# A change to a kernel

A Trainium2 kernel in Tile. Each change is traced through the code before it is run; then its result is given, and at the end why.

## The inputs

From the reference program:

~~~python
D_MODEL = 1024
BATCH = 1
SEQ = 2048
DEPTH = 1
N_MIXERS = 2
N_HEADS = 16
HEAD_DIM = D_MODEL // N_HEADS
KV_LATENT = D_MODEL // 4
IDX_HEADS = 8
IDX_DIM = 64
TOPK_MAX = 256
Q_BLOCK = 128
POOL_WINDOWS = (2, 4, 8, 16)
POOL_GROUPS = len(POOL_WINDOWS)
POOL_GROUP_DIM = D_MODEL // POOL_GROUPS
D_FF = -(-(8 * D_MODEL) // (3 * 256)) * 256
Q_COLS = N_HEADS * HEAD_DIM
QIDX_COLS = IDX_HEADS * IDX_DIM
A_IN_DIM = Q_COLS + KV_LATENT + QIDX_COLS + IDX_DIM + IDX_HEADS
N_A_LAYERS = (DEPTH + N_MIXERS - 1) // N_MIXERS
N_B_LAYERS = DEPTH // N_MIXERS
DEEPNORM_ALPHA = (2 * DEPTH) ** 0.25
DEEPNORM_BETA = (8 * DEPTH) ** -0.25
LN_EPS = 1e-5
RMS_EPS = 1e-6
kernel_name = 'hybrid_dsa_pool_deepnorm'
_drawn_inputs = setup_inputs
def setup_inputs(seed: int = 0) -> dict:
    key = jax.random.key(seed)
    ks = jax.random.split(key, 17)
    nrm = jax.random.normal
    f32 = jnp.float32
    d = D_MODEL
    return {
        'x': nrm(ks[0], (BATCH, SEQ, d), f32),
        'a_w_in': nrm(ks[1], (N_A_LAYERS, d, A_IN_DIM), f32) * d ** -0.5,
        'a_w_uk': nrm(ks[2], (N_A_LAYERS, N_HEADS, KV_LATENT, HEAD_DIM), f32) * KV_LATENT ** -0.5,
        'a_w_uv': nrm(ks[3], (N_A_LAYERS, N_HEADS, KV_LATENT, HEAD_DIM), f32) * KV_LATENT ** -0.5,
        'a_kv_norm_g': 1.0 + 0.02 * nrm(ks[4], (N_A_LAYERS, KV_LATENT), f32),
        'a_w_o': nrm(ks[5], (N_A_LAYERS, Q_COLS, d), f32) * (Q_COLS ** -0.5) * DEEPNORM_BETA,
        'b_w_in': nrm(ks[6], (N_B_LAYERS, d, d), f32) * d ** -0.5,
        'b_w_grp': nrm(ks[7], (N_B_LAYERS, POOL_GROUPS, POOL_GROUP_DIM, POOL_GROUP_DIM), f32) * POOL_GROUP_DIM ** -0.5,
        'b_scale': 1.0 + 0.1 * nrm(ks[8], (N_B_LAYERS, d), f32),
        'b_w_o': nrm(ks[9], (N_B_LAYERS, d, d), f32) * (d ** -0.5) * DEEPNORM_BETA,
        'f_w_gu': nrm(ks[10], (DEPTH, d, 2 * D_FF), f32) * d ** -0.5,
        'f_w_down': nrm(ks[11], (DEPTH, D_FF, d), f32) * (D_FF ** -0.5) * DEEPNORM_BETA,
        'ln_mix_g': 1.0 + 0.02 * nrm(ks[12], (DEPTH, d), f32),
        'ln_mix_b': 0.02 * nrm(ks[13], (DEPTH, d), f32),
        'ln_ffn_g': 1.0 + 0.02 * nrm(ks[14], (DEPTH, d), f32),
        'ln_ffn_b': 0.02 * nrm(ks[15], (DEPTH, d), f32),
    }
def setup_inputs(seed=0):
    import zlib
    import numpy as np
    out = dict(_drawn_inputs(seed))
    spreads = {}
    factors = {'a_kv_norm_g': 8.0,
     'ln_mix_g': 2.771,
     'ln_ffn_g': 8.252,
     'ln_ffn_b': 8.229,
     'ln_mix_b': 6.164}
    for name, (base, spread) in spreads.items():
        noise = np.random.default_rng([zlib.crc32(name.encode()), seed]).standard_normal(out[name].shape)
        drawn = base * np.exp(spread * noise) if base else spread * noise
        out[name] = jnp.asarray(drawn.astype(out[name].dtype))
    for name, factor in factors.items():
        out[name] = (out[name] * factor).astype(out[name].dtype)
    return out
~~~

## The kernel

This version passes the check below. Parts that the changes do not touch are left out, as marked.

~~~python
import math
from contextlib import ExitStack
import numpy as np
import concourse.bass as bass
import concourse.tile as tile
from concourse import mybir
from concourse.masks import make_identity
F32 = mybir.dt.float32
F32R = mybir.dt.float32r
F16 = mybir.dt.float16
BF16 = mybir.dt.bfloat16
I32 = mybir.dt.int32
U16 = mybir.dt.uint16
AF = mybir.ActivationFunctionType
ALU = mybir.AluOpType
AX = mybir.AxisListType
PSUM = bass.MemoryType.PSUM
DRAM = bass.MemoryType.DRAM
P = 128
D = 1024
T = 2048
KT = D // P
H = 16
HD = 64
NPAIR = H // 2
C = 256
IH = 8
TOPK = 256
DFF = 2816
NFF = DFF // P
NB = T // P
QUART = 512
NQUART = T // QUART
BPQ = QUART // P
ALPHA = 2.0 ** 0.25
NEG = -1.0e30
OFF_Q, OFF_C, OFF_QI, OFF_KI, OFF_WI = 0, 1024, 1280, 1792, 1856
WCOLS = 1056
XB = 8
ORDER = [("w", 0), ("i", 0), ("h", 0), ("i", 1), ("i", 2), ("i", 3), ("h", 3), ("h", 2), ("h", 1)]
BITS = {0: [(2, 3)], 1: [(4, 5), (6, 7)], 2: [(8, 9), (10, 11)], 3: [(12, 13), (14, 15)]}
SIGNS = {0: [], 1: [], 2: [], 3: []}
def chunks(n):
    assert n <= 1024 and n != 640
    return [(0, n)] if n <= 512 else [(0, 512), (512, n - 512)]
def wide(n):
    if n == 640:
        c = 384
    elif n <= 1024:
        return [(0, n)]
    else:
        c = {1152: 768, 1280: 768, 1408: 896, 1536: 768, 1664: 768, 1792: 896}.get(n, 1024)
    return [(0, c), (c, n - c)]
def trunk(tc, x, w_in, w_uk, w_uv, kv_g, w_o, w_gu, w_down, lm_g, lm_b, lf_g, lf_b, out, stop=99):
    nc = tc.nc
    store = nc.scalar
    es = ExitStack()
    cst = es.enter_context(tc.tile_pool(name="cst", bufs=1))
    dram = es.enter_context(tc.tile_pool(name="dram", bufs=1, space=DRAM))
    class Banks:
        def __init__(self, name, **tags):
            self.tags = tags
            self.name = name
        def __enter__(self):
            self.cm = tc.tile_pool(name=self.name, bufs=1, space=PSUM, reuse_waits="tile")
            self.pool = self.cm.__enter__()
            return self
        def __exit__(self, *a):
            return self.cm.__exit__(*a)
        def __call__(self, tag):
            n, w = self.tags[tag]
            return self.pool.tile([P, 512 * w], F32, name=tag, tag=tag, bufs=n)
    ident = cst.tile([P, P], F32, name="ident")
    make_identity(nc, ident)
    phalf = cst.tile([P, 1], F32, name="phalf")
    nc.vector.memset(phalf, -0.5)
    one = cst.tile([P, 1], F32, name="one")
    nc.vector.memset(one, 1.0)
    qis = dram.tile([2, IH * HD, T], F32, name="qis")
    qs = dram.tile([NPAIR, 2, P, T], F32, name="qs")
    ks = dram.tile([NPAIR, 2, P, T], F32, name="ks")
    vs = dram.tile([T, D], F32, name="vs")
    os_ = dram.tile([NPAIR, 2, P, T], F32, name="os_")
    hs = dram.tile([T, D], F32, name="hs")
    wkv = dram.tile([4, 2, P, D], F32, name="wkv")
    xs = dram.tile([NQUART, KT, 2, P, QUART], F32, name="xs")
    def f(ap):
        return ap.bitcast(F32)
    def split_lo(lo, src, hi, eng=None):
        (eng or nc.vector).tensor_tensor(out=lo, in0=src, in1=f(hi), op=ALU.subtract)
    def rsqrt_small(pool, var, eps, scale, tag):
        v, y, t, z = (pool.tile([P, 1], F32, name=tag + c, tag=tag + c, bufs=3) for c in "vytz")
        nc.vector.tensor_scalar(out=v, in0=var, scalar1=scale, scalar2=eps, op0=ALU.mult, op1=ALU.add)
        nc.gpsimd.tensor_tensor(out=y, in0=v, in1=phalf, op=ALU.pow)
        nc.vector.tensor_tensor(out=t, in0=y, in1=y, op=ALU.mult)
        nc.vector.tensor_tensor(out=t, in0=t, in1=v, op=ALU.mult)
        nc.vector.tensor_scalar(out=t, in0=t, scalar1=-0.5, scalar2=1.5, op0=ALU.mult, op1=ALU.add)
        nc.vector.tensor_tensor(out=z, in0=t, in1=y, op=ALU.mult)
        return z
    def wview(t, dims):
        n = int(np.prod(dims))
        pat = {2: "p (a b) -> p a b", 3: "p (a b c) -> p a b c"}[len(dims)]
        return t[:, :n].rearrange(pat, **dict(zip("abc", dims)))
    def load_split(pool, tag, dims, loads, nraw=2, nsp=2, cols=WCOLS):
        raw = pool.tile([P, cols], F32, name=tag + "raw", tag=tag + "raw", bufs=nraw)
        hi = pool.tile([P, cols], F32R, name=tag + "hi", tag=tag + "hi", bufs=nsp)
        lo = pool.tile([P, cols], F32R, name=tag + "lo", tag=tag + "lo", bufs=nsp)
        n = int(np.prod(dims))
        for fn, src in loads:
            nc.sync.dma_start(out=fn(wview(raw, dims)), in_=src)
        nc.gpsimd.tensor_scalar(out=hi[:, :n], in0=raw[:, :n], scalar1=1.0, scalar2=1.0, op0=ALU.mult, op1=ALU.mult)
        split_lo(lo[:, :n], raw[:, :n], hi[:, :n], nc.gpsimd)
        return wview(hi, dims), wview(lo, dims)
    def transposed(pool, bk, tag, src, t0, bufs, natbufs=2, spill=None):
        his, los = [], []
        for kt in range(KT):
            xn = pool.tile([P, BPQ, P], F32, name=tag + "n", tag=tag + "n", bufs=natbufs)
            nc.sync.dma_start(out=xn, in_=src[t0:t0 + QUART, kt * P:(kt + 1) * P].rearrange("(a p) c -> p a c", p=P))
            tp = bk("tp")
            for a in range(BPQ):
                nc.tensor.transpose(tp[:, a * P:(a + 1) * P], xn[:, a, :], ident)
            hi = pool.tile([P, QUART], F32R, name=tag + "h", tag=tag + "h", bufs=bufs)
            lo = pool.tile([P, QUART], F32R, name=tag + "l", tag=tag + "l", bufs=bufs)
            nc.scalar.copy(hi, tp)
            split_lo(lo, tp, hi)
            if spill is not None:
                store.dma_start(out=spill[kt, 0], in_=f(hi))
                store.dma_start(out=spill[kt, 1], in_=f(lo))
            his.append(hi)
            los.append(lo)
        return his, los
    def reloaded(pool, tag, src, bufs):
        his, los = [], []
        for kt in range(KT):
            hi = pool.tile([P, QUART], F32R, name=tag + "h", tag=tag + "h", bufs=bufs)
            lo = pool.tile([P, QUART], F32R, name=tag + "l", tag=tag + "l", bufs=bufs)
            nc.sync.dma_start(out=f(hi), in_=src[kt, 0])
            nc.sync.dma_start(out=f(lo), in_=src[kt, 1])
            his.append(hi)
            los.append(lo)
        return his, los
    def mm3(o, terms):
        n = len(terms)
        for i, (lh, ll, rh, rl) in enumerate(terms):
            nc.tensor.matmul(o, lhsT=lh, rhs=rh, start=(i == 0), stop=False)
            nc.tensor.matmul(o, lhsT=lh, rhs=rl, start=False, stop=False)
            nc.tensor.matmul(o, lhsT=ll, rhs=rh, start=False, stop=(i == n - 1))
    w3 = w_in.rearrange("(kt p) c -> p kt c", p=P)
    def kv_weights(pp):
        for i, w in enumerate((w_uk, w_uv)):
            u3 = w.rearrange("h (kt p) d -> p kt h d", p=P)
            for g in range(2):
                wh, wl = load_split(pp, "w", (2, 8, HD), [(lambda v, k=k: v[:, k], u3[:, k, 8 * g:8 * g + 8, :]) for k in range(2)])
                store.dma_start(out=wkv[2 * i + g, 0], in_=f(wh).rearrange("p a b c -> p (a b c)"))
                store.dma_start(out=wkv[2 * i + g, 1], in_=f(wl).rearrange("p a b c -> p (a b c)"))
    def kv_load(pp, i):
        hi = pp.tile([P, WCOLS], F32R, name="whi", tag="whi", bufs=2)
        lo = pp.tile([P, WCOLS], F32R, name="wlo", tag="wlo", bufs=2)
        nc.sync.dma_start(out=f(hi)[:, :D], in_=wkv[i, 0])
        nc.sync.dma_start(out=f(lo)[:, :D], in_=wkv[i, 1])
        return wview(hi, (2, 8, HD)), wview(lo, (2, 8, HD))
    def evac(pp, o, scale, dst, tok):
        hi = pp.tile([P, QUART], F32R, name="evh", tag="evh", bufs=2)
        lo = pp.tile([P, QUART], F32R, name="evl", tag="evl", bufs=2)
        if scale == 1.0:
            nc.scalar.copy(hi, o)
            split_lo(lo, o, hi)
        else:
            nc.scalar.activation(hi, o, AF.Copy, scale=scale)
            nc.vector.scalar_tensor_tensor(lo, o, scale, f(hi), op0=ALU.mult, op1=ALU.subtract)
        store.dma_start(out=dst[0, :, tok], in_=f(hi))
        store.dma_start(out=dst[1, :, tok], in_=f(lo))
    def proj_tile(pp, bk, xx, loads):
        xh, xl = xx
        wh, wl = load_split(pp, "w", (KT, P), loads)
        o = bk("mm")
        mm3(o, [(wh[:, k, :], wl[:, k, :], xh[k], xl[k]) for k in range(KT)])
        return o
    def index_part(pp, bk, st, t):
        t0 = t * QUART
        tok = slice(t0, t0 + QUART)
        xx = transposed(pp, bk, "x", x, t0, XB, spill=xs[t] if t in (1, 2) else None)
        xh, xl = xx
        kst = st["kst"]
        kc = w3[:, :, OFF_KI:OFF_KI + HD]
        o = proj_tile(pp, bk, xx, [(lambda v: v[:, :, 0:HD], kc), (lambda v: v[:, :, HD:P], kc)])
        kh = pp.tile([P, QUART], F32R, name="kh", tag="evh", bufs=2)
        nc.scalar.copy(kh, o)
        nc.vector.tensor_copy(kst[0:HD, tok], f(kh)[0:HD])
        split_lo(kst[HD:P, tok], o[HD:P], kh[HD:P])
        for j in range(IH // 2):
            c0 = OFF_QI + j * P
            o = proj_tile(pp, bk, xx, [(lambda v: v, w3[:, :, c0:c0 + P])])
            evac(pp, o, 0.125, qis[:, j * P:(j + 1) * P], tok)
        halves = [load_split(pp, "w", (4, C + IH), [
            (lambda v: v[:, :, 0:C], w3[:, hf * 4:hf * 4 + 4, OFF_C:OFF_C + C]),
            (lambda v: v[:, :, C:C + IH], w3[:, hf * 4:hf * 4 + 4, OFF_WI:OFF_WI + IH])]) for hf in range(2)]
        cth = pp.tile([P, 2, QUART], F32R, name="cth")
        ctl = pp.tile([P, 2, QUART], F32R, name="ctl")
        st["ct"] = cth, ctl
        for a in range(BPQ):
            sl = slice(a * P, (a + 1) * P)
            cb = bk("mm")
            mm3(cb[:, :C + IH], [(xh[k][:, sl], xl[k][:, sl], halves[k // 4][0][:, k % 4, :], halves[k // 4][1][:, k % 4, :]) for k in range(KT)])
            wi = st["wi"][t * BPQ + a]
            nc.vector.tensor_scalar(out=wi, in0=cb[:, C:C + IH], scalar1=float(np.float32(IH ** -0.5)), scalar2=None, op0=ALU.mult)
            sq = pp.tile([P, C], F32, name="sq", tag="cn", bufs=2)
            ss = pp.tile([P, 1], F32, name="ss", tag="ss", bufs=4)
            nc.scalar.activation(sq, cb[:, :C], AF.Square, accum_out=ss)
            rs = rsqrt_small(pp, ss, 1e-6, 1.0 / C, "rms")
            cn = pp.tile([P, C], F32, name="cn", tag="cn", bufs=2)
            nc.vector.scalar_tensor_tensor(cn, cb[:, :C], rs, st["gb"], op0=ALU.mult, op1=ALU.mult)
            tp = bk("tp")
            for k in range(2):
                nc.tensor.transpose(tp[:, k * P:(k + 1) * P], cn[:, k * P:(k + 1) * P], ident)
            tv = tp[:, :2 * P].rearrange("p (k q) -> p k q", k=2)
            nc.scalar.copy(cth[:, :, sl], tv)
            split_lo(ctl[:, :, sl], tv, cth[:, :, sl])
        return xx
    def scores(pp, bk, st, b):
        q0 = b * P
        wi = st["wi"][b]
        for h in range(IH):
            if h % 4 == 0:
                qd = pp.tile([P, 2, 4, P], F32R, name="qd", tag="qd", bufs=2)
                for e in range(2):
                    for c in range(2):
                        nc.sync.dma_start(out=f(qd)[e * HD:(e + 1) * HD, c],
                                          in_=qis[c, h * HD:(h + 4) * HD, q0:q0 + P].rearrange("(h d) t -> d h t", d=HD))
            for (w0, wn) in wide((b + 1) * P):
                o = bk("sc")
                for (s0, n) in chunks(wn):
                    for c in range(2):
                        nc.tensor.matmul(o[:, s0:s0 + n], lhsT=qd[:, c, h % 4, :], rhs=st["kst"][:, w0 + s0:w0 + s0 + n], start=(c == 0), stop=(c == 1))
                rl = pp.tile([P, 1024], F32, name="rl", tag="rl", bufs=2)
                nc.scalar.activation(rl[:, :wn], o[:, :wn], AF.Relu)
                sv = S[b][:, w0:w0 + wn]
                if h == 0:
                    nc.vector.tensor_scalar(out=sv, in0=rl[:, :wn], scalar1=wi[:, 0:1], scalar2=None, op0=ALU.mult)
                else:
                    nc.vector.scalar_tensor_tensor(sv, rl[:, :wn], wi[:, h:h + 1], sv, op0=ALU.mult, op1=ALU.add)
        dg = S[b][:, q0:q0 + P]
        nc.gpsimd.affine_select(out=dg, in_=dg, pattern=[[-1, P]], compare_op=ALU.is_ge, fill=NEG, base=0, channel_multiplier=1)
    def heads_part(pp, bk, st, t, xx):
        t0 = t * QUART
        tok = slice(t0, t0 + QUART)
        if xx is None:
            xx = reloaded(pp, "x", xs[t], XB)
        for j in range(NPAIR):
            o = proj_tile(pp, bk, xx, [(lambda v: v, w3[:, :, j * P:(j + 1) * P])])
            evac(pp, o, 0.125, qs[j], tok)
    def kv_part(pp, bk, st, t):
        t0 = t * QUART
        tok = slice(t0, t0 + QUART)
        cth, ctl = st["ct"]
        for g in range(2):
            wh, wl = kv_load(pp, g)
            for jj in range(4):
                o = bk("mm")
                w2 = slice(2 * jj, 2 * jj + 2)
                mm3(o, [(wh[:, k, w2, :], wl[:, k, w2, :], cth[:, k, :], ctl[:, k, :]) for k in range(2)])
                evac(pp, o, 1.0, ks[4 * g + jj], tok)
        for g in range(2):
            wh, wl = kv_load(pp, 2 + g)
            for a in range(BPQ):
                sl = slice(a * P, (a + 1) * P)
                o = bk("mm")
                mm3(o, [(cth[:, k, sl], ctl[:, k, sl], wh[:, k, :, :], wl[:, k, :, :]) for k in range(2)])
                ve = pp.tile([P, 512], F32, name="ve", tag="evl", bufs=2)
                nc.scalar.copy(ve, o)
                store.dma_start(out=vs[t0 + a * P:t0 + (a + 1) * P, g * 512:(g + 1) * 512], in_=ve)
    def small(tk, tag, dt=F32, m=1, bufs=2):
        return tk.tile([P, m], dt, name=tag, tag=tag, bufs=bufs)
    def col(t, i):
        return t[:, i:i + 1]
    def topk_bits(tk, grp):
        n = len(grp)
        u = []
        for b in grp:
            L = (b + 1) * P
            v = tk.tile([P, T], BF16, name="v16", tag="v16", bufs=4)
            nc.scalar.copy(v[:, :L], S[b].bitcast(BF16).rearrange("p (l two) -> p l two", two=2)[:, :, 1])
            u.append(v)
        cnt = small(tk, "cnt", m=n)
        ft = tk.tile([P, T], F32, name="ft", tag="ft", bufs=1)
        def count(data, thr):
            for i, b in enumerate(grp):
                L = (b + 1) * P
                nc.vector.tensor_scalar(out=ft.bitcast(data[i].dtype)[:, :L], in0=data[i][:, :L], scalar1=col(thr, i), scalar2=None,
                                        op0=ALU.is_ge, op1=ALU.add, accum_out=col(cnt, i))
        cand, gb_, fc, base, top, ex, scl, inv = (small(tk, k, I32, n) for k in ("cand", "gbit", "fc", "base", "top", "ex", "scl", "inv"))
        zero, exf, cf, gf, thr = (small(tk, k, F32, n) for k in ("zero", "exf", "cf", "gf", "thr"))
        nc.vector.memset(zero, 0.0)
        count(u, zero)
        nc.vector.tensor_scalar(out=gb_, in0=cnt, scalar1=float(TOPK), scalar2=-1.0, op0=ALU.is_lt, op1=ALU.mult)
        nc.vector.tensor_scalar(out=cand, in0=gb_, scalar1=-65536, scalar2=1 << 30, op0=ALU.bitwise_and, op1=ALU.bitwise_xor)
        for bit in range(30, 15, -1):
            count(u, cand.bitcast(F32))
            nc.vector.tensor_scalar(out=gb_, in0=cnt, scalar1=float(TOPK), scalar2=float(1 << bit), op0=ALU.is_lt, op1=ALU.mult)
            nxt = (1 << (bit - 1)) if bit > 16 else 0
            nc.vector.scalar_tensor_tensor(cand, gb_, nxt, cand, op0=ALU.bitwise_xor, op1=ALU.bitwise_xor)
        nc.vector.tensor_scalar(out=fc, in0=cand, scalar1=31, scalar2=65535, op0=ALU.arith_shift_right, op1=ALU.bitwise_and)
        nc.vector.tensor_tensor(out=base, in0=cand, in1=fc, op=ALU.bitwise_or)
        nc.vector.tensor_scalar(out=top, in0=base, scalar1=65535, scalar2=None, op0=ALU.bitwise_xor)
        nc.vector.tensor_scalar(out=ex, in0=cand, scalar1=0x7f800000, scalar2=None, op0=ALU.bitwise_and)
        nc.vector.tensor_scalar(out=exf, in0=ex, scalar1=-1.0, scalar2=float(277 << 23), op0=ALU.mult, op1=ALU.add)
        nc.vector.tensor_scalar(out=scl, in0=exf, scalar1=float(253 << 23), scalar2=None, op0=ALU.min)
        nc.vector.tensor_scalar(out=inv, in0=scl, scalar1=-1.0, scalar2=float(254 << 23), op0=ALU.mult, op1=ALU.add)
        basef, sclf, invf, topf = (t.bitcast(F32) for t in (base, scl, inv, top))
        lo = []
        for i, b in enumerate(grp):
            L = (b + 1) * P
            nc.vector.tensor_scalar(out=ft[:, :L], in0=S[b], scalar1=col(basef, i), scalar2=col(topf, i), op0=ALU.max, op1=ALU.min)
            v = tk.tile([P, T], U16, name="u16", tag="v16", bufs=4)
            nc.vector.tensor_scalar(out=v[:, :L], in0=ft[:, :L], scalar1=col(basef, i), scalar2=col(sclf, i), op0=ALU.subtract, op1=ALU.mult)
            lo.append(v)
        nc.vector.memset(cf, 32768.0)
        for bit in range(15, -1, -1):
            count(lo, cf)
            nc.vector.tensor_scalar(out=gf, in0=cnt, scalar1=float(TOPK), scalar2=-float(1 << bit), op0=ALU.is_lt, op1=ALU.mult)
            nxt = float(1 << (bit - 1)) if bit > 0 else 0.0
            nc.vector.scalar_tensor_tensor(cf, gf, nxt, cf, op0=ALU.add, op1=ALU.add)
        nc.vector.tensor_tensor(out=thr, in0=cf, in1=invf, op=ALU.mult)
        nc.vector.tensor_tensor(out=thr, in0=thr, in1=basef, op=ALU.add)
        for i, b in enumerate(grp):
            select(tk, b, col(thr, i), ft)
    def topk_signs(tk, b):
        L = (b + 1) * P
        ps_ = tk.tile([P, T], BF16, name="sj", tag="v16", bufs=4)
        sm, g = small(tk, "ssum", bufs=4), small(tk, "sg", I32, bufs=4)
        nf = small(tk, "nf", I32, bufs=4)
        def signs(bias):
            nc.scalar.activation(ps_[:, :L], S[b], AF.Sign, bias=bias, accum_out=sm)
        lim = float(2 * TOPK - 1 - L)
        signs(0.0)
        nc.vector.tensor_scalar(out=g, in0=sm, scalar1=lim, scalar2=-1.0, op0=ALU.is_lt, op1=ALU.mult)
        nc.vector.tensor_scalar(out=nf, in0=g, scalar1=-(1 << 30), scalar2=None, op0=ALU.bitwise_xor)
        for bit in range(30, -1, -1):
            signs(nf.bitcast(F32))
            nc.vector.tensor_scalar(out=g, in0=sm, scalar1=lim, scalar2=float(1 << bit), op0=ALU.is_lt, op1=ALU.mult)
            nxt = (1 << (bit - 1)) if bit > 0 else 0
            nc.vector.scalar_tensor_tensor(nf, g, nxt, nf, op0=ALU.bitwise_xor, op1=ALU.bitwise_xor)
        ft = tk.tile([P, T], F32, name="ft", tag="ft", bufs=1)
        fb, sgn, lo, hi, lo2, thr = (small(tk, "t" + k, I32) for k in ("fb", "sgn", "lo", "hi", "lo2", "thr"))
        cnt, dg, lo1, c1, nc_ = (small(tk, "t" + k) for k in ("cnt", "dg", "lo1", "c1", "nc"))
        nc.vector.tensor_scalar(out=fb, in0=nf, scalar1=-(1 << 31), scalar2=None, op0=ALU.bitwise_xor)
        nc.vector.tensor_scalar(out=ft[:, :L], in0=S[b], scalar1=fb.bitcast(F32), scalar2=None, op0=ALU.is_gt, op1=ALU.add, accum_out=cnt)
        nc.vector.tensor_scalar(out=sgn, in0=fb, scalar1=31, scalar2=None, op0=ALU.arith_shift_right)
        nc.vector.tensor_scalar(out=dg, in0=sgn, scalar1=2.0, scalar2=1.0, op0=ALU.mult, op1=ALU.add)
        nc.vector.scalar_tensor_tensor(dg, cnt, float(TOPK), dg, op0=ALU.is_ge, op1=ALU.mult)
        nc.vector.tensor_scalar(out=lo, in0=fb, scalar1=65535, scalar2=None, op0=ALU.bitwise_and)
        nc.vector.tensor_scalar(out=hi, in0=fb, scalar1=-65536, scalar2=None, op0=ALU.bitwise_and)
        nc.vector.tensor_tensor(out=lo1, in0=lo, in1=dg, op=ALU.add)
        nc.vector.tensor_scalar(out=c1, in0=lo1, scalar1=65536.0, scalar2=None, op0=ALU.is_ge)
        nc.vector.scalar_tensor_tensor(nc_, lo1, 0.0, c1, op0=ALU.is_lt, op1=ALU.subtract)
        nc.vector.scalar_tensor_tensor(hi, nc_, -65536.0, hi, op0=ALU.mult, op1=ALU.add)
        nc.vector.tensor_copy(lo2, lo1)
        nc.vector.tensor_scalar(out=lo2, in0=lo2, scalar1=65535, scalar2=None, op0=ALU.bitwise_and)
        nc.vector.tensor_tensor(out=thr, in0=hi, in1=lo2, op=ALU.bitwise_or)
        select(tk, b, thr.bitcast(F32), ft)
    def select(tk, b, thr, ft):
        L = (b + 1) * P
        nthr, sgn, neq, r = (small(tk, "s" + k) for k in ("nthr", "sgn", "neq", "r"))
        nc.vector.tensor_scalar(out=nthr, in0=thr, scalar1=-1.0, scalar2=None, op0=ALU.mult)
        s = tk.tile([P, T], BF16, name="s", tag="v16", bufs=4)
        u = tk.tile([P, T], BF16, name="u", tag="v16", bufs=4)
        nc.scalar.activation(s[:, :L], S[b], AF.Sign, bias=nthr, accum_out=sgn)
        nc.scalar.activation(u[:, :L], s[:, :L], AF.Square, accum_out=neq)
        nc.vector.tensor_tensor(out=r, in0=sgn, in1=neq, op=ALU.add)
        nc.vector.tensor_scalar(out=r, in0=r, scalar1=0.5, scalar2=-float(TOPK), op0=ALU.mult, op1=ALU.add)
        nc.vector.tensor_tensor_scan(ft[:, :L], one.broadcast_to([P, L]), u[:, :L], r, op0=ALU.add, op1=ALU.subtract)
        nc.vector.scalar_tensor_tensor(ft[:, :L], s[:, :L], 4096.0, ft[:, :L], op0=ALU.mult, op1=ALU.subtract)
        o0 = T - P - b * P
        nc.vector.scalar_tensor_tensor(S[b], ft[:, :L], 1.0e30, kd[:, o0:o0 + L], op0=ALU.mult, op1=ALU.min)
    class later:
        def __enter__(self):
            self.p = tc.cur_priority
            tc.cur_priority = self.p + 1000000
        def __exit__(self, *a):
            tc.cur_priority = self.p
    def attention(ap, bk, qlo, nk, nsm):
        part = max(w for b in range(qlo // P, nk // P) for _, w in wide((b + 1) * P))
        for j in range(NPAIR):
            kk = []
            for e in range(2):
                kt_ = ap.tile([P, nk], F32R, name="kk", tag="kk", bufs=4)
                for c in range(2):
                    nc.sync.dma_start(out=f(kt_)[c * HD:(c + 1) * HD], in_=ks[j, c, e * HD:(e + 1) * HD, 0:nk])
                kk.append(kt_)
            vv = ap.tile([P, nk // P, P], F32, name="vv", tag="vv", bufs=2)
            nc.sync.dma_start(out=vv, in_=vs[0:nk, j * P:(j + 1) * P].rearrange("(a p) c -> p a c", p=P))
            for g in range((nk - qlo) // 256):
                q0 = qlo + g * 256
                b0 = q0 // P
                pr = {}
                rsum = [ap.tile([P, 2], F32, name="rsum", tag="rsum", bufs=4) for _ in range(2)]
                for e in range(2):
                    slope = float(np.float32(2.0 ** (-8.0 * (2 * j + e + 1) / H)))
                    qd = ap.tile([P, 2, 256], F32R, name="aqd", tag="aqd", bufs=4)
                    for r in range(2):
                        nc.sync.dma_start(out=f(qd)[r * HD:(r + 1) * HD], in_=qs[j, :, e * HD:(e + 1) * HD, q0:q0 + 256].rearrange("c d t -> d c t"))
                    for i in range(2):
                        b = b0 + i
                        L = (b + 1) * P
                        mx = ap.tile([P, 2], F32, name="mx", tag="mx", bufs=4)
                        su = ap.tile([P, 2], F32, name="su", tag="su", bufs=4)
                        nm = ap.tile([P, 1], F32, name="nm", tag="nm", bufs=4)
                        ws = wide(L)
                        pr[e, i] = []
                        for wi_, (w0, wn) in enumerate(ws):
                            bh = ap.tile([P, part], F32, name="bh", tag="bh", bufs=3)
                            nc.gpsimd.tensor_scalar(out=bh[:, :wn], in0=S[b][:, w0:w0 + wn], scalar1=slope, scalar2=1.0, op0=ALU.mult, op1=ALU.mult)
                            sm = ap.tile([P, part], F32, name="sm", tag="sm", bufs=nsm)
                            pr[e, i].append((w0, wn, sm))
                            o = bk("mm")
                            for (s0, n) in chunks(wn):
                                for c in range(2):
                                    nc.tensor.matmul(o[:, s0:s0 + n], lhsT=qd[:, c, i * P:(i + 1) * P], rhs=kk[e][:, w0 + s0:w0 + s0 + n], start=(c == 0), stop=(c == 1))
                            nc.vector.tensor_tensor_reduce(out=sm[:, :wn], in0=o[:, :wn], in1=bh[:, :wn], scale=1.0, scalar=-3.0e38,
                                                           op0=ALU.add, op1=ALU.max, accum_out=col(mx, wi_))
                        nc.vector.tensor_reduce(out=nm, in_=mx[:, :len(ws)], axis=AX.X, op=ALU.max, negate=True)
                        for wi_, (w0, wn, sm) in enumerate(pr[e, i]):
                            nc.scalar.activation(sm[:, :wn], sm[:, :wn], AF.Exp, bias=nm, accum_out=col(su, wi_))
                        if len(ws) == 2:
                            nc.vector.tensor_tensor(out=col(su, 0), in0=col(su, 0), in1=col(su, 1), op=ALU.add)
                        nc.vector.reciprocal(col(rsum[i], e), col(su, 0))
                def prob(e, i, kb):
                    for (w0, wn, sm) in pr[e, i]:
                        if w0 <= kb * P < w0 + wn:
                            return sm[:, kb * P - w0:(kb + 1) * P - w0]
                ob = bk("oc")
                for kb2 in range(0, b0 + 2, 2):
                    for e in range(2):
                        tp = bk("tp")
                        last = kb2 == b0
                        for k in range(2):
                            for i in range(2):
                                if last and k == 1 and i == 0:
                                    continue
                                at = (k * 2 + i) * P
                                nc.tensor.transpose(tp[:, at:at + P], prob(e, i, kb2 + k), ident)
                        pt = ap.tile([P, 512], F32, name="pt", tag="pt", bufs=6)
                        if last:
                            nc.any.tensor_copy(pt[:, 0:256], tp[:, 0:256])
                            nc.any.tensor_copy(pt[:, 384:512], tp[:, 384:512])
                        else:
                            nc.any.tensor_copy(pt, tp)
                        for k in range(2):
                            kb = kb2 + k
                            lo_ = P if (last and k == 1) else 0
                            nc.tensor.matmul(ob[e * HD:(e + 1) * HD, lo_:256], lhsT=vv[:, kb, e * HD:(e + 1) * HD],
                                             rhs=pt[:, k * 256 + lo_:(k + 1) * 256], start=(kb == 0), stop=(kb == b0 + 1))
                rb = bk("tp")
                for i in range(2):
                    rr = ap.tile([P, 2, HD], F32, name="rr", tag="rr", bufs=2)
                    nc.vector.tensor_copy(rr, rsum[i].rearrange("p (e o) -> p e o", o=1).broadcast_to([P, 2, HD]))
                    nc.tensor.transpose(rb[:, i * P:(i + 1) * P], rr.rearrange("p e d -> p (e d)"), ident)
                rt = ap.tile([P, 256], F32, name="rt", tag="rt", bufs=2)
                nc.scalar.copy(rt, rb[:, :256])
                of = ap.tile([P, 256], F32, name="of", tag="of", bufs=2)
                nc.vector.tensor_tensor(out=of, in0=ob[:, :256], in1=rt, op=ALU.mult)
                oh = ap.tile([P, 256], F32R, name="oh", tag="oh", bufs=2)
                ol = ap.tile([P, 256], F32R, name="ol", tag="ol", bufs=2)
                nc.scalar.copy(oh, of)
                split_lo(ol, of, oh, nc.gpsimd)
                store.dma_start(out=os_[j, 0, :, q0:q0 + 256], in_=f(oh))
                store.dma_start(out=os_[j, 1, :, q0:q0 + 256], in_=f(ol))
    def ln_consts(pool, g, b, tag):
        gt = pool.tile([P, D], F32, name=tag + "g")
        bt = pool.tile([P, D], F32, name=tag + "b")
        nc.sync.dma_start(out=gt, in_=g[0:1, :].broadcast_to([P, D]))
        nc.sync.dma_start(out=bt, in_=b[0:1, :].broadcast_to([P, D]))
        return gt, bt
    def layer_norm(pool, r, gt, bt, tag):
        st = pool.tile([P, 2, 6], F32, name=tag + "st", tag=tag + "st", bufs=2)
        for k in range(2):
            nc.vector.bn_stats(st[:, k, :], r[:, k * 512:(k + 1) * 512])
        mv = pool.tile([P, 2], F32, name=tag + "mv", tag=tag + "mv", bufs=2)
        nc.vector.bn_aggr(mv, st.rearrange("p a b -> p (a b)"))
        rs = rsqrt_small(pool, mv[:, 1:2], 1e-5, 1.0, tag)
        nc.vector.tensor_scalar(out=r, in0=r, scalar1=mv[:, 0:1], scalar2=rs, op0=ALU.subtract, op1=ALU.mult)
        nc.vector.tensor_tensor(out=r, in0=r, in1=gt, op=ALU.mult)
        nc.vector.tensor_tensor(out=r, in0=r, in1=bt, op=ALU.add)
    def out_proj(wp, bk):
# ... lines 485 to 487 left out
        for k in range(KT):
            hi = wp.tile([P, D], F32R, name=f"woh{k}")
            lo = wp.tile([P, D], F32R, name=f"wol{k}")
            raw = wp.tile([P, D], F32, name="woraw", tag="woraw", bufs=2)
# ... lines 492 to 496 left out
        for b in range(NB):
            rows = slice(b * P, (b + 1) * P)
            oh = wp.tile([P, NPAIR, P], F32R, name="oth", tag="oth", bufs=2)
            ol = wp.tile([P, NPAIR, P], F32R, name="otl", tag="otl", bufs=2)
            nc.sync.dma_start(out=f(oh), in_=os_[:, 0, :, rows].rearrange("j p t -> p j t"))
            nc.sync.dma_start(out=f(ol), in_=os_[:, 1, :, rows].rearrange("j p t -> p j t"))
            xr = wp.tile([P, D], F32, name="xr", tag="xr", bufs=2)
            nc.sync.dma_start(out=xr, in_=x[rows, :])
            r = wp.tile([P, D], F32, name="r", tag="r", bufs=2)
# ... lines 506 to 512 left out
    PARTS = [2] * 11
    def ffn(fp, bk):
        gt, bt = ln_consts(fp, lf_g, lf_b, "lf")
        g3 = w_gu.rearrange("(kt p) c -> p kt c", p=P)
        TH = T // 2
        for half in range(2):
# ... lines 519 to 524 left out
            ya = [fp.tile([P, D], F32, name="ya", tag="ya", bufs=8) for _ in range(8)]
            f0 = 0
            for pi, npt in enumerate(PARTS):
                gs, wd = [], []
                for jj in range(npt):
# ... lines 530 to 532 left out
                    raw = fp.tile([P, D], F32, name="wdraw", tag="wdraw", bufs=1)
                    dh = fp.tile([P, D], F32R, name="wdh", tag="wdh", bufs=3)
                    dl = fp.tile([P, D], F32R, name="wdl", tag="wdl", bufs=3)
# ... lines 536 to 539 left out
                    gh = fp.tile([P, TH], F32R, name="gh", tag="gh", bufs=3)
                    gl = fp.tile([P, TH], F32R, name="gl", tag="gl", bufs=3)
                    for q in range(2):
# ... lines 543 to 547 left out
                        sl_ = fp.tile([P, QUART], F32, name="sil", tag="sil", bufs=2)
# ... lines 549 to 553 left out
                for a in range(8):
                    sl = slice(a * P, (a + 1) * P)
                    for n in range(2):
# ... lines 557 to 559 left out
                        if pi == 0:
                            nc.scalar.copy(ya[a][:, cs], o)
                        else:
                            nc.vector.tensor_tensor(out=ya[a][:, cs], in0=o, in1=ya[a][:, cs], op=ALU.add)
                f0 += npt
            for a in range(8):
                rows = slice(t0 + a * P, t0 + (a + 1) * P)
                hr = fp.tile([P, D], F32, name="hr", tag="hr", bufs=1)
                nc.sync.dma_start(out=hr, in_=hs[rows, :])
                nc.vector.scalar_tensor_tensor(ya[a], hr, ALPHA, ya[a], op0=ALU.mult, op1=ALU.add)
                layer_norm(fp, ya[a], gt, bt, "l2")
                store.dma_start(out=out[rows, :], in_=ya[a])
    with tc.tile_pool(name="sbp", bufs=1, reuse_waits="tile") as sbp:
        kd = sbp.tile([P, T], F16, name="kd")
        S = {b: sbp.tile([P, (b + 1) * P], F32, name=f"S{b}") for b in range(8, NB)}
        with later():
            kdi = S[NB - 1].bitcast(I32)
            nc.gpsimd.iota(kdi, pattern=[[1, T]], base=-(T - P), channel_multiplier=-1)
            nc.vector.tensor_copy(kd, kdi)
        with tc.tile_pool(name="tk", bufs=1, reuse_waits="tile") as tk:
            with tc.tile_pool(name="s0p", bufs=1, reuse_waits="tile") as s0p:
                S.update({b: s0p.tile([P, (b + 1) * P], F32, name=f"S{b}") for b in range(8)})
                with later():
                    for b in range(2):
                        o0 = T - P - b * P
                        L = (b + 1) * P
                        nc.vector.tensor_copy(S[b], kd[:, o0:o0 + L])
                        dg = S[b][:, b * P:L]
                        nc.gpsimd.affine_select(out=dg, in_=dg, pattern=[[-1, P]], compare_op=ALU.is_ge, fill=NEG, base=0, channel_multiplier=1)
                with tc.tile_pool(name="pp", bufs=1, reuse_waits="tile") as pp, Banks("psp", mm=(2, 1), sc=(2, 2), tp=(2, 1)) as bk:
                    st = {"gb": pp.tile([P, C], F32, name="gb"), "kst": pp.tile([P, T], F32R, name="kst"),
                          "wi": [pp.tile([P, IH], F32, name=f"wi{b}") for b in range(NB)]}
                    nc.sync.dma_start(out=st["gb"], in_=kv_g[0:1, :].broadcast_to([P, C]))
                    done = {}
                    for what, t in ORDER:
                        if what == "w":
                            kv_weights(pp)
                        elif what == "i":
                            done[t] = index_part(pp, bk, st, t)
                            for b in range(max(2, t * BPQ), (t + 1) * BPQ):
                                scores(pp, bk, st, b)
                            kv_part(pp, bk, st, t)
                            with later():
                                for grp in BITS[t]:
                                    topk_bits(tk, grp)
                                for b in SIGNS[t]:
                                    topk_signs(tk, b)
                        else:
                            heads_part(pp, bk, st, t, done[t] if t in (0, 3) else None)
                if stop > 1:
                    with tc.tile_pool(name="ap0", bufs=1, reuse_waits="tile") as ap, Banks("psa", mm=(2, 2), tp=(2, 1), oc=(2, 1)) as bk:
                        attention(ap, bk, 0, 1024, 10)
            if stop > 2:
                with tc.tile_pool(name="ap1", bufs=1, reuse_waits="tile") as ap, Banks("psb", mm=(2, 2), tp=(2, 1), oc=(2, 1)) as bk:
                    attention(ap, bk, 1024, 1536, 12)
        if stop > 3:
            with tc.tile_pool(name="ap2", bufs=1, reuse_waits="tile") as ap, Banks("psc", mm=(2, 2), tp=(2, 1), oc=(2, 1)) as bk:
                attention(ap, bk, 1536, 2048, 14)
    if stop > 4:
        with tc.tile_pool(name="wp", bufs=1, reuse_waits="tile") as wp, Banks("psw", mm=(4, 1)) as bk:
            out_proj(wp, bk)
    if stop > 5:
        with tc.tile_pool(name="fp", bufs=1, reuse_waits="tile") as fp, Banks("psf", mm=(4, 1), tp=(2, 1), oc=(2, 1)) as bk:
            ffn(fp, bk)
    es.close()
_INS = ['x', 'a_w_in', 'a_w_uk', 'a_w_uv', 'a_kv_norm_g', 'a_w_o', 'f_w_gu', 'f_w_down', 'ln_mix_g', 'ln_mix_b', 'ln_ffn_g', 'ln_ffn_b']
def program(stop=99):
    import concourse.bacc as bacc
    nc = bacc.Bacc("TRN2", target_bir_lowering=False, num_devices=1)
    shapes = dict(x=(T, D), a_w_in=(D, 1864), a_w_uk=(H, C, HD), a_w_uv=(H, C, HD), a_kv_norm_g=(1, C), a_w_o=(D, D),
                  f_w_gu=(D, 2 * DFF), f_w_down=(DFF, D), ln_mix_g=(1, D), ln_mix_b=(1, D), ln_ffn_g=(1, D), ln_ffn_b=(1, D))
    aps = [nc.dram_tensor("in_" + k, shapes[k], F32, kind="ExternalInput").ap() for k in _INS]
    out = nc.dram_tensor("out_0", (T, D), F32, kind="ExternalOutput").ap()
    with tile.TileContext(nc, schedule_with_timeline_sim=True) as tc:
        trunk(tc, *aps, out, stop=stop)
    return nc, shapes
def kernel(**inputs):
    from concourse.bass_utils import run_bass_kernel_spmd
    nc, shapes = program()
    arrays = {"in_" + k: np.ascontiguousarray(inputs[k]).reshape(shapes[k]) for k in _INS}
    r = run_bass_kernel_spmd(nc, [arrays], core_ids=[0])
    return r.results[0]["out_0"].reshape(1, T, D)
~~~

## The check

Each version is built for the chip and then run in the instruction-level simulator with its race detector on. The run must end, and the outputs must be finite and agree with the reference within bounds. A version can fail by a data race, a semaphore race, a deadlock, NaN or inf, wrong values, a read of memory that it has not written, or a refusal by the build. The simulator fills memory that was never written with NaN and refuses most reads of bytes that still belong to an earlier tile. Tile gives a tile its slot at its first write; tiles of one tag take their slots in the order in which the code first writes them, while other ready work may be reordered; a deadlock over slots is found when the kernel is built.

## Change 1, to the kernel above

~~~diff
--- before.py
+++ after.py
@@ -37,7 +37,8 @@
 OFF_Q, OFF_C, OFF_QI, OFF_KI, OFF_WI = 0, 1024, 1280, 1792, 1856
 WCOLS = 1056
 XB = 8
-ORDER = [("w", 0), ("i", 0), ("h", 0), ("i", 1), ("i", 2), ("i", 3), ("h", 3), ("h", 2), ("h", 1)]
+ORDER = [("i", 0), ("h", 0), ("i", 1), ("i", 2), ("i", 3), ("h", 3), ("h", 2), ("h", 1)]
+POOLH = (2, 4, 6)
 BITS = {0: [(2, 3)], 1: [(4, 5), (6, 7)], 2: [(8, 9), (10, 11)], 3: [(12, 13), (14, 15)]}
 SIGNS = {0: [], 1: [], 2: [], 3: []}
 def chunks(n):
@@ -111,14 +112,21 @@
         nc.gpsimd.tensor_scalar(out=hi[:, :n], in0=raw[:, :n], scalar1=1.0, scalar2=1.0, op0=ALU.mult, op1=ALU.mult)
         split_lo(lo[:, :n], raw[:, :n], hi[:, :n], nc.gpsimd)
         return wview(hi, dims), wview(lo, dims)
-    def transposed(pool, bk, tag, src, t0, bufs, natbufs=2, spill=None):
+    def transposed(pool, bk, tag, src, t0, bufs, natbufs=2, nat=None, spill=None):
         his, los = [], []
         for kt in range(KT):
-            xn = pool.tile([P, BPQ, P], F32, name=tag + "n", tag=tag + "n", bufs=natbufs)
-            nc.sync.dma_start(out=xn, in_=src[t0:t0 + QUART, kt * P:(kt + 1) * P].rearrange("(a p) c -> p a c", p=P))
+            if nat is not None:
+                if kt % 4 == 0:
+                    for a in range(BPQ):
+                        nc.sync.dma_start(out=nat[a][:, kt * P:(kt + 4) * P], in_=src[t0 + a * P:t0 + (a + 1) * P, kt * P:(kt + 4) * P])
+                xn = [nat[a][:, kt * P:(kt + 1) * P] for a in range(BPQ)]
+            else:
+                xt = pool.tile([P, BPQ, P], F32, name=tag + "n", tag=tag + "n", bufs=natbufs)
+                nc.sync.dma_start(out=xt, in_=src[t0:t0 + QUART, kt * P:(kt + 1) * P].rearrange("(a p) c -> p a c", p=P))
+                xn = [xt[:, a, :] for a in range(BPQ)]
             tp = bk("tp")
             for a in range(BPQ):
-                nc.tensor.transpose(tp[:, a * P:(a + 1) * P], xn[:, a, :], ident)
+                nc.tensor.transpose(tp[:, a * P:(a + 1) * P], xn[a], ident)
             hi = pool.tile([P, QUART], F32R, name=tag + "h", tag=tag + "h", bufs=bufs)
             lo = pool.tile([P, QUART], F32R, name=tag + "l", tag=tag + "l", bufs=bufs)
             nc.scalar.copy(hi, tp)
@@ -160,14 +168,12 @@
         nc.sync.dma_start(out=f(lo)[:, :D], in_=wkv[i, 1])
         return wview(hi, (2, 8, HD)), wview(lo, (2, 8, HD))
     def evac(pp, o, scale, dst, tok):
+        raw = pp.tile([P, QUART], F32, name="evr", tag="evr", bufs=2)
         hi = pp.tile([P, QUART], F32R, name="evh", tag="evh", bufs=2)
         lo = pp.tile([P, QUART], F32R, name="evl", tag="evl", bufs=2)
-        if scale == 1.0:
-            nc.scalar.copy(hi, o)
-            split_lo(lo, o, hi)
-        else:
-            nc.scalar.activation(hi, o, AF.Copy, scale=scale)
-            nc.vector.scalar_tensor_tensor(lo, o, scale, f(hi), op0=ALU.mult, op1=ALU.subtract)
+        nc.scalar.activation(raw, o, AF.Copy, scale=scale)
+        nc.scalar.copy(hi, raw)
+        nc.gpsimd.tensor_tensor(out=lo, in0=raw, in1=f(hi), op=ALU.subtract)
         store.dma_start(out=dst[0, :, tok], in_=f(hi))
         store.dma_start(out=dst[1, :, tok], in_=f(lo))
     def proj_tile(pp, bk, xx, loads):
@@ -179,7 +185,8 @@
     def index_part(pp, bk, st, t):
         t0 = t * QUART
         tok = slice(t0, t0 + QUART)
-        xx = transposed(pp, bk, "x", x, t0, XB, spill=xs[t] if t in (1, 2) else None)
+        n0 = 8 if t == 1 else 12
+        xx = transposed(pp, bk, "x", x, t0, XB, nat=[S[b] for b in range(n0, n0 + 4)], spill=xs[t] if t in (1, 2) else None)
         xh, xl = xx
         kst = st["kst"]
         kc = w3[:, :, OFF_KI:OFF_KI + HD]
@@ -192,6 +199,8 @@
             c0 = OFF_QI + j * P
             o = proj_tile(pp, bk, xx, [(lambda v: v, w3[:, :, c0:c0 + P])])
             evac(pp, o, 0.125, qis[:, j * P:(j + 1) * P], tok)
+        if t == 0:
+            kv_weights(pp)
         halves = [load_split(pp, "w", (4, C + IH), [
             (lambda v: v[:, :, 0:C], w3[:, hf * 4:hf * 4 + 4, OFF_C:OFF_C + C]),
             (lambda v: v[:, :, C:C + IH], w3[:, hf * 4:hf * 4 + 4, OFF_WI:OFF_WI + IH])]) for hf in range(2)]
@@ -221,6 +230,7 @@
         q0 = b * P
         wi = st["wi"][b]
         for h in range(IH):
+            eng = nc.gpsimd if h in POOLH else nc.vector
             if h % 4 == 0:
                 qd = pp.tile([P, 2, 4, P], F32R, name="qd", tag="qd", bufs=2)
                 for e in range(2):
@@ -238,7 +248,7 @@
                 if h == 0:
                     nc.vector.tensor_scalar(out=sv, in0=rl[:, :wn], scalar1=wi[:, 0:1], scalar2=None, op0=ALU.mult)
                 else:
-                    nc.vector.scalar_tensor_tensor(sv, rl[:, :wn], wi[:, h:h + 1], sv, op0=ALU.mult, op1=ALU.add)
+                    eng.scalar_tensor_tensor(sv, rl[:, :wn], wi[:, h:h + 1], sv, op0=ALU.mult, op1=ALU.add)
         dg = S[b][:, q0:q0 + P]
         nc.gpsimd.affine_select(out=dg, in_=dg, pattern=[[-1, P]], compare_op=ALU.is_ge, fill=NEG, base=0, channel_multiplier=1)
     def heads_part(pp, bk, st, t, xx):
@@ -380,6 +390,7 @@
             tc.cur_priority = self.p
     def attention(ap, bk, qlo, nk, nsm):
         part = max(w for b in range(qlo // P, nk // P) for _, w in wide((b + 1) * P))
+        pcopy = nc.scalar.copy if nk < T else nc.any.tensor_copy
         for j in range(NPAIR):
             kk = []
             for e in range(2):
@@ -393,7 +404,8 @@
                 q0 = qlo + g * 256
                 b0 = q0 // P
                 pr = {}
-                rsum = [ap.tile([P, 2], F32, name="rsum", tag="rsum", bufs=4) for _ in range(2)]
+                su = ap.tile([P, 2, 2, 2], F32, name="su", tag="su", bufs=2)
+                rsum = ap.tile([P, 4], F32, name="rsum", tag="rsum", bufs=2)
                 for e in range(2):
                     slope = float(np.float32(2.0 ** (-8.0 * (2 * j + e + 1) / H)))
                     qd = ap.tile([P, 2, 256], F32R, name="aqd", tag="aqd", bufs=4)
@@ -403,7 +415,6 @@
                         b = b0 + i
                         L = (b + 1) * P
                         mx = ap.tile([P, 2], F32, name="mx", tag="mx", bufs=4)
-                        su = ap.tile([P, 2], F32, name="su", tag="su", bufs=4)
                         nm = ap.tile([P, 1], F32, name="nm", tag="nm", bufs=4)
                         ws = wide(L)
                         pr[e, i] = []
@@ -420,10 +431,15 @@
                                                            op0=ALU.add, op1=ALU.max, accum_out=col(mx, wi_))
                         nc.vector.tensor_reduce(out=nm, in_=mx[:, :len(ws)], axis=AX.X, op=ALU.max, negate=True)
                         for wi_, (w0, wn, sm) in enumerate(pr[e, i]):
-                            nc.scalar.activation(sm[:, :wn], sm[:, :wn], AF.Exp, bias=nm, accum_out=col(su, wi_))
-                        if len(ws) == 2:
-                            nc.vector.tensor_tensor(out=col(su, 0), in0=col(su, 0), in1=col(su, 1), op=ALU.add)
-                        nc.vector.reciprocal(col(rsum[i], e), col(su, 0))
+                            nc.scalar.activation(sm[:, :wn], sm[:, :wn], AF.Exp, bias=nm, accum_out=su[:, i, e, wi_:wi_ + 1])
+                one_ = [len(wide((b0 + i + 1) * P)) == 1 for i in range(2)]
+                if all(one_):
+                    nc.vector.reciprocal(rsum.rearrange("p (i e o) -> p i e o", i=2, o=1), su[:, :, :, 0:1])
+                else:
+                    if one_[0]:
+                        nc.vector.memset(su[:, 0, :, 1:2], 0.0)
+                    nc.vector.tensor_reduce(out=rsum, in_=su.rearrange("p i e w -> p (i e) w"), axis=AX.X, op=ALU.add)
+                    nc.vector.reciprocal(rsum, rsum)
                 def prob(e, i, kb):
                     for (w0, wn, sm) in pr[e, i]:
                         if w0 <= kb * P < w0 + wn:
@@ -441,10 +457,10 @@
                                 nc.tensor.transpose(tp[:, at:at + P], prob(e, i, kb2 + k), ident)
                         pt = ap.tile([P, 512], F32, name="pt", tag="pt", bufs=6)
                         if last:
-                            nc.any.tensor_copy(pt[:, 0:256], tp[:, 0:256])
-                            nc.any.tensor_copy(pt[:, 384:512], tp[:, 384:512])
+                            pcopy(pt[:, 0:256], tp[:, 0:256])
+                            pcopy(pt[:, 384:512], tp[:, 384:512])
                         else:
-                            nc.any.tensor_copy(pt, tp)
+                            pcopy(pt, tp)
                         for k in range(2):
                             kb = kb2 + k
                             lo_ = P if (last and k == 1) else 0
@@ -453,7 +469,7 @@
                 rb = bk("tp")
                 for i in range(2):
                     rr = ap.tile([P, 2, HD], F32, name="rr", tag="rr", bufs=2)
-                    nc.vector.tensor_copy(rr, rsum[i].rearrange("p (e o) -> p e o", o=1).broadcast_to([P, 2, HD]))
+                    nc.vector.tensor_copy(rr, rsum[:, 2 * i:2 * i + 2].rearrange("p (e o) -> p e o", o=1).broadcast_to([P, 2, HD]))
                     nc.tensor.transpose(rb[:, i * P:(i + 1) * P], rr.rearrange("p e d -> p (e d)"), ident)
                 rt = ap.tile([P, 256], F32, name="rt", tag="rt", bufs=2)
                 nc.scalar.copy(rt, rb[:, :256])
@@ -573,9 +589,10 @@
         kd = sbp.tile([P, T], F16, name="kd")
         S = {b: sbp.tile([P, (b + 1) * P], F32, name=f"S{b}") for b in range(8, NB)}
         with later():
-            kdi = S[NB - 1].bitcast(I32)
-            nc.gpsimd.iota(kdi, pattern=[[1, T]], base=-(T - P), channel_multiplier=-1)
-            nc.vector.tensor_copy(kd, kdi)
+            kdi = S[NB - 5].bitcast(I32)
+            for k in range(2):
+                nc.gpsimd.iota(kdi[:, :T // 2], pattern=[[1, T // 2]], base=k * T // 2 - (T - P), channel_multiplier=-1)
+                nc.vector.tensor_copy(kd[:, k * T // 2:(k + 1) * T // 2], kdi[:, :T // 2])
         with tc.tile_pool(name="tk", bufs=1, reuse_waits="tile") as tk:
             with tc.tile_pool(name="s0p", bufs=1, reuse_waits="tile") as s0p:
                 S.update({b: s0p.tile([P, (b + 1) * P], F32, name=f"S{b}") for b in range(8)})
@@ -592,9 +609,7 @@
                     nc.sync.dma_start(out=st["gb"], in_=kv_g[0:1, :].broadcast_to([P, C]))
                     done = {}
                     for what, t in ORDER:
-                        if what == "w":
-                            kv_weights(pp)
-                        elif what == "i":
+                        if what == "i":
                             done[t] = index_part(pp, bk, st, t)
                             for b in range(max(2, t * BPQ), (t + 1) * BPQ):
                                 scores(pp, bk, st, b)
@@ -607,13 +622,13 @@
                         else:
                             heads_part(pp, bk, st, t, done[t] if t in (0, 3) else None)
                 if stop > 1:
-                    with tc.tile_pool(name="ap0", bufs=1, reuse_waits="tile") as ap, Banks("psa", mm=(2, 2), tp=(2, 1), oc=(2, 1)) as bk:
+                    with tc.tile_pool(name="ap0", bufs=1, reuse_waits="tile") as ap, Banks("psa", mm=(2, 2), tp=(3, 1), oc=(1, 1)) as bk:
                         attention(ap, bk, 0, 1024, 10)
             if stop > 2:
-                with tc.tile_pool(name="ap1", bufs=1, reuse_waits="tile") as ap, Banks("psb", mm=(2, 2), tp=(2, 1), oc=(2, 1)) as bk:
+                with tc.tile_pool(name="ap1", bufs=1, reuse_waits="tile") as ap, Banks("psb", mm=(2, 2), tp=(3, 1), oc=(1, 1)) as bk:
                     attention(ap, bk, 1024, 1536, 12)
         if stop > 3:
-            with tc.tile_pool(name="ap2", bufs=1, reuse_waits="tile") as ap, Banks("psc", mm=(2, 2), tp=(2, 1), oc=(2, 1)) as bk:
+            with tc.tile_pool(name="ap2", bufs=1, reuse_waits="tile") as ap, Banks("psc", mm=(2, 2), tp=(3, 1), oc=(1, 1)) as bk:
                 attention(ap, bk, 1536, 2048, 14)
     if stop > 4:
         with tc.tile_pool(name="wp", bufs=1, reuse_waits="tile") as wp, Banks("psw", mm=(4, 1)) as bk:
~~~

### Trace

Step 1. The hunks in order.
- `ORDER` loses `("w", 0)`, and `POOLH = (2, 4, 6)` is new.
- `transposed` takes `nat`: x is staged in S tiles instead of the `xn` tag.
- `evac` gets a `raw` tile, tag `evr`, bufs 2; the residual moves to gpsimd.
- `index_part` passes S[12..15], or S[8..11] for t == 1, as `nat`, and calls `kv_weights` when t == 0.
- `scores` picks gpsimd for heads 2, 4, 6.
- `attention`: `pcopy`; `su` becomes [P,2,2,2], bufs 2; `rsum` becomes [P,4], bufs 2; the row sums are combined once per group.
- `rr` reads `rsum[:, 2*i:2*i+2]`.
- `kdi` moves to S[11] in two halves.
- The `"w"` branch goes from the loop.
- The attention pools take `tp=(3,1), oc=(1,1)`.

Step 2. `kv_weights` moved. It writes `wkv` inside `index_part` at t = 0, after the four `qis` projections and before `halves`. The first reader is `kv_load(pp, g)` in `kv_part(…, 0)`, called after `index_part` returns. All of it traces in that order, so each `wkv` read follows its write. The tags whi and wlo have two slots; each kv_weights pair is used only by its stores, and `halves` then takes both slots. No projection tile is still pending a later traced use. It closes.

Step 3. Staging in S. Do the widths fit? `nat[a][:, kt*P:(kt+4)*P]` with kt = 0 and 4 covers columns 0..511 and 512..1023. The narrowest tile is S[8], with 1152 columns. Each `xn[a]` is [P,128], written by the DMA at kt % 4 == 0 ahead of the transpose. Are staged bytes clobbered? At t = 1 the DMAs go to S[8..11], and scores for blocks 8..11 come only at t = 2, where staging uses S[12..15]. At t = 3 staging uses S[12..15], and scores for 12..15 are traced after all the transposes. Head 0 writes the full width of `sv` by `tensor_scalar`, without reading S. Reuse is inside one tile, so Tile's access tracking orders it. The `xs` spill for t in (1, 2) is unaffected. It closes.

Step 4. `kdi` in S[11], 1536 int32 wide; 1024 are used. For k = 0 the base is 0 - 1920, for k = 1 it is 1024 - 1920 = -896. Element c of half k is k*1024 + c - 1920 - p, which equals the old value at the full column. Both are traced first; the second iota waits for the first copy, and the t = 1 DMA into S[11] waits for the second copy. These low-priority instructions depend on nothing that follows them, so no cycle arises. kd is written whole.

Step 5. `evac`. `raw` is SBUF, hi is F32R in SBUF, and gpsimd reads raw and hi, both SBUF, writing lo in SBUF. The Trainium skill's PSUM page forbids GpSimd a PSUM operand; none is given here. Space: `evr` adds 2 × 2048 B, while `xn` in pp, 2 × 4 × 128 × 4 = 4096 B, is gone. The net is zero. The value is scale*o split as before.

Step 6. Pool heads. `eng.scalar_tensor_tensor(sv, rl…, wi…, sv…)` has rl, wi and sv in SBUF. Whether the builder accepts this instruction on gpsimd is not stated in the Trainium skill. The sum over heads is read-modify-write on one tile, traced in head order, so Tile waits between engines. This stays a residual doubt, not a finding.

Step 7. PSUM. mm 2 × 2 banks, tp 3, oc 1 add up to 8, the full count. With one `oc` slot, the next group's first `ob` matmul waits for the `of` multiply, which traces earlier and needs only `rt` and `ob`. `rb` takes one of three tp slots, and each tp tile is consumed by its copy. No circular wait follows. `pcopy` is ScalarE from PSUM to SBUF, legal; `last` skips columns 256:384, and the last matmul reads 384:512 for k = 1.

Step 8. The row sums. Does each word of `su` that is read get written? Writer: `accum_out=su[:, i, e, wi_:wi_ + 1]`, one word for each part in `wide(L)`. Readers: `su[:, :, :, 0:1]` if both blocks have one part, otherwise `su.rearrange("p i e w -> p (i e) w")`, all eight words.

In ap0, qlo = 0 and nk = 1024, giving g = 0..3, b0 = 0, 2, 4, 6.
- b0 = 0: L = 128, 256, one part each. `one_ = [True, True]`, only word 0 read.
- b0 = 2: L = 384, 512, again [True, True].
- b0 = 4: L = 640 and 768. `wide(640)` takes `if n == 640: c = 384` and returns [(0,384),(384,256)], two parts. `wide(768)` takes `n <= 1024` and returns one. So `one_ = [False, True]`.

The guard is `if one_[0]: nc.vector.memset(su[:, 0, :, 1:2], 0.0)`. With one_[0] False nothing is zeroed. Written words are su[:,0,:,0], su[:,0,:,1] and su[:,1,:,0]. The words su[:,1,0,1] and su[:,1,1,1] have no writer, yet the `tensor_reduce` reads them.

Step 9. Could an earlier generation have filled them? `su` has two slots and a new tile each group. Group 0 takes one slot and group 1 the other, writing only word 0 of each entry; group 2 reuses the first. Word 1 of i = 1 is therefore unwritten in that slot in any generation so far. The ap0 pool opens after pp closes, so the bytes below may be leftovers of a pp tile or never written. Either way the read is of bytes this tile did not write, at j = 0, g = 2, on every schedule. The removed code added `col(su, 1)` only under `if len(ws) == 2`, per block, and that guard has no counterpart for i = 1.

Step 10. Remaining places. b0 = 6: L = 896, 1024, [True, True]. b0 = 8 to 14: L from 1152 up, two parts each, all eight words written. So only b0 = 4 is exposed. `rsum` order is (i e), and `rr` reads columns 2i, 2i+1, which matches. The 4-D view of rsum, [P,2,2,1], matches the `su[:, :, :, 0:1]` shape.

Step 11. Weighing. One fault is certain: at b0 = 4 in the first attention pool, the reduce reads two words of `su` that nothing wrote. If the read were let through, NaN or a stale number would enter the row sums of block 5, but the read itself comes first. A build refusal of the gpsimd `scalar_tensor_tensor` is possible only and would precede it. The forecast is a refused read of unwritten memory.

Verdict before the run: it reads memory that it has not written, or goes out of bounds (chance of passing: 3 in 100).

### Result

The version was refused by the build.

~~~text
ValueError: I-670: Engine Pool is invalid for TensorScalarPtr instruction. Must be DVE. A scalar_tensor_tensor runs only on the Vector engine (DVE), and the compiler refuses the program. Use nc.vector.scalar_tensor_tensor
  line 653, in kernel: nc, shapes = program()
  line 649, in program: trunk(tc, *aps, out, stop=stop)
  line 615, in trunk: scores(pp, bk, st, b)
  line 251, in scores: eng.scalar_tensor_tensor(sv, rl[:, :wn], wi[:, h:h + 1], sv, op0=ALU.mult, op1=ALU.add)
~~~

## Trying a fix

The message names line 251 of the failing version: `eng.scalar_tensor_tensor(sv, rl[:, :wn], wi[:, h:h + 1], sv, ...)` in `scores`. The new `eng = nc.gpsimd if h in POOLH else nc.vector` gives it to Pool for heads 2, 4 and 6, and that fused instruction must run on DVE. Step 6 left this open. A repair must keep these heads on Pool through an accepted instruction. The kernel already uses `nc.gpsimd.tensor_tensor`, so a multiply by the broadcast weight and an add into `sv` supply the same sum. Behind the refusal stands the fault of step 8: at `b0 = 4`, `one_` is [False, True], the memset covers only block 0, and the reduce reads two unwritten words of `su`. Each block with one part needs its second word zeroed.

~~~diff
--- before.py
+++ after.py
@@ -231,5 +231,4 @@
         wi = st["wi"][b]
         for h in range(IH):
-            eng = nc.gpsimd if h in POOLH else nc.vector
             if h % 4 == 0:
                 qd = pp.tile([P, 2, 4, P], F32R, name="qd", tag="qd", bufs=2)
@@ -248,6 +247,9 @@
                 if h == 0:
                     nc.vector.tensor_scalar(out=sv, in0=rl[:, :wn], scalar1=wi[:, 0:1], scalar2=None, op0=ALU.mult)
+                elif h in POOLH:
+                    nc.gpsimd.tensor_tensor(out=rl[:, :wn], in0=rl[:, :wn], in1=wi[:, h:h + 1].broadcast_to([P, wn]), op=ALU.mult)
+                    nc.gpsimd.tensor_tensor(out=sv, in0=rl[:, :wn], in1=sv, op=ALU.add)
                 else:
-                    eng.scalar_tensor_tensor(sv, rl[:, :wn], wi[:, h:h + 1], sv, op0=ALU.mult, op1=ALU.add)
+                    nc.vector.scalar_tensor_tensor(sv, rl[:, :wn], wi[:, h:h + 1], sv, op0=ALU.mult, op1=ALU.add)
         dg = S[b][:, q0:q0 + P]
         nc.gpsimd.affine_select(out=dg, in_=dg, pattern=[[-1, P]], compare_op=ALU.is_ge, fill=NEG, base=0, channel_multiplier=1)
@@ -437,6 +439,7 @@
                     nc.vector.reciprocal(rsum.rearrange("p (i e o) -> p i e o", i=2, o=1), su[:, :, :, 0:1])
                 else:
-                    if one_[0]:
-                        nc.vector.memset(su[:, 0, :, 1:2], 0.0)
+                    for i in range(2):
+                        if one_[i]:
+                            nc.vector.memset(su[:, i, :, 1:2], 0.0)
                     nc.vector.tensor_reduce(out=rsum, in_=su.rearrange("p i e w -> p (i e) w"), axis=AX.X, op=ALU.add)
                     nc.vector.reciprocal(rsum, rsum)
~~~

No fused instruction goes to Pool any more. Both replacements are `tensor_tensor` with every operand in SBUF, and the product is written over `rl`, so no tile or space is added. Multiply and add keep the order of heads. At `b0 = 4` the reduce now finds all eight words written. The remaining risks are a refusal of the zero-step broadcast on Pool, a rounding difference near the top-k threshold, and a further fault in staging or pool space. A pass is likely. Chance of passing: 83 in 100.

The patched version passed the check.

The run confirms that the check accepts two Pool `tensor_tensor` calls for heads 2, 4 and 6; it was not run on a chip. The patch cures the refusal and gives up only the fused form, one instruction becoming two. "A repair must keep these heads on Pool" is too strong: `nc.vector.scalar_tensor_tensor` is accepted by the message's own advice. The `memset` hunk was not tested alone, so the pass does not prove it was needed.

## Why change 1 failed

The deciding rule comes from the message: a `scalar_tensor_tensor` runs only on the Vector engine, wherever its operands lie. Before the change every printed call of it was on `nc.vector`, so these lines never met the rule.

The build stopped in `scores`, before `attention` was traced, so no run reached the unwritten `su` words.

On a chip. The build refuses this version, so no program exists and nothing reaches a chip.

The trace in hindsight. Step 6 visited the deciding line and stopped short. It checked that the operands lie in SBUF and that the heads are ordered, then set the engine question aside as "a residual doubt, not a finding", and step 11 called a refusal "possible only" and forecast a refused read of unwritten memory, although it said that a build refusal would come first.

The printed code gave a warning. Its `nc.gpsimd` calls are `tensor_scalar`, `tensor_tensor`, `affine_select` and `iota`, and none is a `scalar_tensor_tensor`. That does not prove the rule, but it shows that the hunk used the instruction on an engine where no printed passing line had used it.

Steps 8 to 10 recount correctly that two words of `su` have no writer at b0 = 4. No run of the failing version reached that read. The patched version zeroes those words and passed, which agrees with the steps but does not test them alone.

Step 7 is loose in saying that `pcopy` is ScalarE: that holds for nk below T, while in the third attention pool, where nk = T, it is still `nc.any.tensor_copy`. This has no part in the refusal.

To carry over. When a change moves an instruction to another engine, settle first whether that engine has that exact instruction, and look for a passing use of it there; `scalar_tensor_tensor` is accepted only on the Vector engine, however legal its operands' memory is.
